# A change to a kernel

A Trainium2 kernel in raw Bass. Each change is traced through the code before it is run; then its result is given, and at the end why.

## The inputs

From the reference program:

~~~python
D_MODEL = 1024
BATCH = 1
SEQ = 512
DEPTH = 2
N_EVEN = (DEPTH + 1) // 2
N_ODD = DEPTH // 2
D_FF = 2816
MIX_WIDTH = D_MODEL
HALF = MIX_WIDTH // 2
CONV_WIDTH = 4
RG_WIDTH = HALF
RG_BLOCKS = 8
RG_BLK = RG_WIDTH // RG_BLOCKS
RG_C = 8.0
ML_HEADS = 4
ML_DH = HALF // ML_HEADS
ML_CHUNK = 64
ML_NORM_EPS = 1e-6
RK_WIDTH = HALF
RK_HEADS = 8
RK_DH = RK_WIDTH // RK_HEADS
RK_DECAY_LORA = 32
RK_A_LORA = 32
RK_G_LORA = 64
RK_NORM_EPS = 64e-5
GLA_HEADS = 4
GLA_DK = 64
GLA_DV = HALF // GLA_HEADS
GLA_GATE_LORA = 16
GLA_TAU = 16.0
GLA_CHUNK = 64
GLA_NORM_EPS = 1e-5
DEEPNORM_ALPHA = (2.0 * DEPTH) ** 0.25
DEEPNORM_BETA = (8.0 * DEPTH) ** -0.25
LN_EPS = 1e-5
EVEN_SIZES = (RG_WIDTH, RG_WIDTH, 2 * HALF, HALF, HALF, 2 * ML_HEADS)
EVEN_IN = sum(EVEN_SIZES)
RK_SIZES = (RK_WIDTH, RK_WIDTH, RK_WIDTH, RK_DECAY_LORA, RK_A_LORA, RK_G_LORA)
RK_IN = sum(RK_SIZES)
GLA_SIZES = (GLA_HEADS * GLA_DK, GLA_HEADS * GLA_DK, HALF, GLA_GATE_LORA, HALF)
GRID_W = 64
NA_KH = 8
def setup_inputs(seed=0):
    out = dict(first_inputs(seed))
    for name, value in second_inputs(seed + 1).items():
        if name != "x":
            out[name + "_2"] = value
    return out
def setup_inputs(seed=0):
    import zlib
    import numpy as np
    out = dict(_drawn_inputs(seed))
    spreads = {}
    factors = {'mem_norm_g_2': 2.716}
    for name, (base, spread) in spreads.items():
        noise = np.random.default_rng([zlib.crc32(name.encode()), seed]).standard_normal(out[name].shape)
        drawn = base * np.exp(spread * noise) if base else spread * noise
        out[name] = __import__('jax').numpy.asarray(drawn.astype(out[name].dtype))
    for name, factor in factors.items():
        out[name] = (out[name] * factor).astype(out[name].dtype)
    return out
~~~

## The kernel

This version passes the check below. Parts that the changes do not touch are left out, as marked.

~~~python
from contextlib import ExitStack, nullcontext
import numpy as np
import concourse.bass as bass
from concourse import mybir
from dataclasses import dataclass
F32 = mybir.dt.float32
F32R = mybir.dt.float32r
ALU = mybir.AluOpType
ACT = mybir.ActivationFunctionType
AX_X = mybir.AxisListType.X
P = 128
S = 512
# ... lines 13 to 35 left out
    def __init__(self, sem, base=PRIME):
        self.sem, self.base = sem, base
    def at(self, n):
        return self.base + n
# ... lines 40 to 62 left out
    at = 0
# ... lines 64 to 119 left out
    at, out = 0, {}
# ... lines 121 to 129 left out
        at = start[name]
# ... lines 131 to 192 left out
def program(nc, t):
# ... lines 194 to 197 left out
    with ctx:
# ... lines 199 to 242 left out
        bank_free = [signal("bank_free0"), signal("bank_free1")]
        dve_chain, act_chain = signal("dve_chain"), signal("act_chain")
# ... lines 245 to 250 left out
        attended, h_ready, y_ready, pair_ready = (signal(n) for n in ("attended", "h_ready", "y_ready", "pair_ready"))
# ... lines 252 to 311 left out
        def linear(pe, out, s, at, kts, hi, lo, first=True, last=True, group=True):
# ... lines 313 to 329 left out
        def stage_block(joined=False):
            if not joined:
                blocks.close()
                open_block[0] = blocks.enter_context(nc.Block())
            return nullcontext(open_block[0])
        def quarter(w, q):
            return w.rearrange("p (v c) -> p v c", v=2)[:, :, 256 * q:256 * q + 256]
        with stage_block() as block:
# ... lines 338 to 511 left out
        def centre_vector(dve, n, scale, b, before=BEFORE, shift=SHIFT):
# ... lines 513 to 623 left out
        def swiglu(l, which):
# ... lines 625 to 628 left out
            with scope:
# ... lines 630 to 641 left out
                with stage_block(True) as block:
# ... lines 643 to 789 left out
        def mixer_out(l, begun, rest, ready):
# ... lines 791 to 794 left out
            with scope:
# ... lines 796 to 806 left out
                with stage_block(True) as block:
# ... lines 808 to 893 left out
                def at(kb, *shape, rows=P):
                    n = int(np.prod(shape))
                    ap = arena[0:rows, kb * 256:kb * 256 + n]
                    return ap.rearrange("p (a b) -> p a b", b=shape[-1])
# ... lines 898 to 905 left out
        def even_project(n0, at, U, QK, O, VT, fr, rate, ucol):
# ... lines 907 to 915 left out
            with stage_block(True) as block:
# ... lines 917 to 922 left out
                def _(pe):
                    def chunk(i, u):
                        s = (n0 + u) % 2
                        pe.wait_ge(lo_ready.sem, i * 2 + (PRIME + n0 + u + 1))
                        pe.wait_ge(bank_free[u].sem, bank_free[u].at(0) + i)
# ... lines 928 to 936 left out
                    def turn_v():
                        pe.wait_ge(bank_free[0].sem, bank_free[0].at(4))
# ... lines 939 to 960 left out
                def _(act):
                    ch = Chain(act, act_chain)
                    split = ahead(split_hi, act, n0, n, 1)
                    def leave(j, out, k, f):
# ... lines 965 to 967 left out
                        ins.then_inc(bank_free[j % 2].sem, 1)
# ... lines 969 to 977 left out
                    for j in range(n):
# ... lines 979 to 987 left out
                        elif j == GATES:
# ... lines 989 to 991 left out
                            ins.then_inc(bank_free[j % 2].sem, 1)
                            act.wait_ge(bank_free[j % 2].sem, bank_free[j % 2].at(j // 2 + 1))
# ... lines 994 to 1035 left out
                        elif j >= OO:
                            if j == OO:
                                silu(6)
                                silu(7)
                                act.wait_ge(y_ready.sem, y_ready.at(4))
                            leave(j, O, 2 * (j - OO), ACT.Sigmoid)
                @block.vector
                def _(dve):
                    ch = Chain(dve, dve_chain)
                    split = ahead(split_lo, dve, n0, n, 1)
                    def causal_conv(j, out, k, name, tiles, done):
# ... lines 1047 to 1056 left out
                                ins = dve.scalar_tensor_tensor(out=o, in0=b(v)[:, 0:S - d], scalar=w(v, i), in1=o,
                                                               op0=ALU.mult, op1=ALU.add)
                                ch.add(ins)
                        ch.wait()
                        dve.sem_inc(done.sem, 2)
                        dve.sem_inc(bank_free[j % 2].sem, 1)
                    def rg_scan(k):
                        dve.wait_ge(gates_ready.sem, gates_ready.at(12 + k + 1))
                        ch.add(dve.tensor_scalar(E[:, k, :], E[:, k, :], -1.0, 1.0, ALU.mult, ALU.add))
                        ch.add(dve.tensor_tensor(I[:, k, :], I[:, k, :], R[:, k, :], ALU.mult))
                        ch.wait()
                        ch.add(dve.tensor_tensor_scan(U[:, k, :], E[:, k, :], I[:, k, :], 0.0, ALU.mult, ALU.add))
                        dve.wait_ge(bank_free[0].sem, bank_free[0].at(3))
                        ch.wait()
                        dve.tensor_tensor(U[:, k, :], U[:, k, :], RG[:, k, :], ALU.mult).then_inc(y_ready.sem, 1)
                    lead_vector(dve, n0)
                    for j in range(n):
                        if j > 1:
                            split(j // 2, j % 2)
                        if j < GATES:
                            causal_conv(j, U, 2 * j, "rg_conv", 4, u_ready)
                        if j == 1:
                            lam = cols[:, col_at["rg_lambda"]:col_at["rg_lambda"] + 4]
                            ch.add(dve.tensor_scalar(rate[:, 4:8], lam, -1.0, 0.0, ALU.mult, ALU.max))
                            dve.wait_ge(decay_ready.sem, decay_ready.at(1))
                            ch.wait()
                            ch.add(dve.tensor_tensor(rate[:, 0:4], rate[:, 0:4], rate[:, 4:8], ALU.add))
                            ch.wait()
                            ch.add(dve.tensor_scalar(rate[:, 4:8], rate[:, 0:4], -8.0, None, ALU.mult))
                            ch.wait()
                            dve.tensor_scalar(rate[:, 0:4], rate[:, 0:4], 4.0, None, ALU.mult).then_inc(inflow_ready.sem, 1)
                        elif j == RGG:
                            ch.add(dve.memset(fr[:, 5, :], 1.0))
                            dve.wait_ge(rows_ready.sem, rows_ready.at(1))
                            ch.add(dve.tensor_scalar(rows[:, 1, :], rows[:, 1, :], 0.0, None, ALU.min))
                            ch.wait()
                            ch.add(dve.tensor_tensor(fr[:, 0, :], rows[:, 1, :], fr[:, 0, :], ALU.subtract))
                            ch.wait()
                            ch.add(dve.tensor_tensor_scan(fr[:, 1, :], fr[:, 5, :], fr[:, 0, :], 0.0, ALU.mult, ALU.add))
                            ch.wait()
                            dve.tensor_tensor(fr[:, 2, :], rows[:, 0, :], fr[:, 1, :], ALU.subtract).then_inc(frame_ready.sem, 1)
                            dve.wait_ge(frame_ready.sem, frame_ready.at(1))
                            ch.add(dve.tensor_tensor_scan(fr[:, 3, :], fr[:, 2, :], fr[:, 2, :], 0.0, ALU.max, ALU.max))
                            ch.wait()
                            ch.add(dve.tensor_tensor(fr[:, 4, :], fr[:, 1, :], fr[:, 3, :], ALU.add))
                        elif j == VV:
                            dve.wait_ge(gates_ready.sem, gates_ready.at(4))
                            for k in range(4):
                                ch.add(dve.tensor_tensor(I[:, k, :], I[:, k, :], U[:, k, :], ALU.mult))
                        elif j == VV + 1:
                            dve.wait_ge(gates_ready.sem, gates_ready.at(12))
                            for k in range(4):
                                ch.add(dve.tensor_scalar(E[:, k, :], E[:, k, :], 1.0, None, ALU.add))
                            ch.wait()
                            for k in range(4):
                                ch.add(dve.tensor_tensor(I[:, k, :], I[:, k, :], E[:, k, :], ALU.mult))
                            for k in range(4):
                                ins = dve.tensor_tensor(E[:, k, :], TH[:, k, :], E[:, k, :], ALU.mult)
                            ins.then_inc(centred.sem, 1)
                            dve.wait_ge(centred.sem, centred.at(1))
                        if QKK <= j < OO:
                            causal_conv(j, QK, 2 * (j - QKK), "ml_conv", 8, qk_ready)
                            if j < QKK + 2:
                                rg_scan(2 * (j - QKK))
                                rg_scan(2 * (j - QKK) + 1)
                @block.gpsimd
                def _(pool):
                    lead_pool(pool)
            loads.advance(16)
            end_stage(bank_free0=7, bank_free1=6, psum_ready=4, act_chain=4, decay_ready=1, gates_ready=16, inflow_ready=1,
                      y_ready=4, u_ready=4, qk_ready=8, rows_ready=1, frame_ready=1, centred=1, vt_psum=NS + 1, vt_ready=NS,
                      dve_chain=6 * 8 + 3 + 6 + 4 + 8 + 4 * 3, **lead_counts())
        def mlstm(at, U, QK, O, VT, fr, ucol):
            H4, ST = 4, S // P
            scale = float(P) ** -0.5
            W = [at(56 + 8 * m, ST, S) for m in range(2)]
            EM = at(88, 2, S)
            H = at(8, 2, S)
            sq, rs = at(32, 2, S), at(36, 2, S)
            def span(st):
                return slice(st * P, S)
            def score_at(st):
                return bank[min(st, 2)][:, span(st)] if st < 3 else bank[2][:, 0:P]
            with stage_block() as block:
                @block.tensor
                def _(pe):
                    def frame(h):
                        pe.wait_ge(weight_arg.sem, weight_arg.at(h))
                        pe.wait_ge(floor_ready.sem, floor_ready.at(h))
                        pe.matmul(bank[6][:, :], const[f"pick{h}"][0:4], fr[:, 3, :], start=True, stop=True)
                        pe.matmul(bank[7][:, :], const[f"pick{h}"][0:4], fr[:, 4, :], start=True, stop=True)\
                            .then_inc(psum_ready.sem, 1)
                    def scores(h):
                        pe.wait_ge(inflow_ready.sem, inflow_ready.at(ST * h))
                        for st in range(ST):
                            mm = pe.matmul(score_at(st), QK[:, 4 + h, st * P:(st + 1) * P], QK[:, h, span(st)],
                                           start=True, stop=True)
                        mm.then_inc(score_ready.sem, 1)
                    def sums(h):
                        pe.wait_ge(h_ready.sem, h_ready.at(h))
                        for st in range(ST):
                            pe.wait_ge(masked.sem, masked.at(ST * h + st + 1))
                            pe.matmul(bank[4][:, span(st)], VT[:, st, h * P:(h + 1) * P], W[h % 2][:, st, span(st)],
                                      start=st == 0, stop=st == ST - 1)
                            mm = pe.matmul(bank[5][:, span(st)], const["ones"], W[h % 2][:, st, span(st)],
                                           start=st == 0, stop=st == ST - 1)
                        mm.then_inc(attended.sem, 1)
                    def mean(h):
                        pe.wait_ge(h_ready.sem, h_ready.at(h + 1))
                        pe.wait_ge(scale_ready.sem, scale_ready.at(2 * h - 1))
                        pe.matmul(bank[3][:, :], const["mean_p"], H[:, h % 2, :], start=True, stop=True).then_inc(mean_ready.sem, 1)
                    def variance(h):
                        pe.wait_ge(square_ready.sem, square_ready.at(h + 1))
                        pe.matmul(bank[3][:, :], const["mean_p"], sq[:, h % 2, :], start=True, stop=True).then_inc(square_used.sem, 1)
                    frame(0)
                    scores(0)
                    for h in range(H4 + 1):
                        if h:
                            mean(h - 1)
                        if h + 1 < H4:
                            frame(h + 1)
                        if h == H4:
                            pe.wait_ge(split_ready.sem, split_ready.at(4))
                            part_of_output(pe, c_next[0], 1, range(0, 4), True)
                        if h < H4:
                            sums(h)
                        if h:
                            variance(h - 1)
                        if h + 1 < H4:
                            scores(h + 1)
                        if h == H4 - 1:
                            pe.wait_ge(lo_ready.sem, PRIME + c_next[0] + 1)
                            pe.wait_ge(split_ready.sem, split_ready.at(4))
                            part_of_output(pe, c_next[0], 0, range(0, 4), True)
                @block.scalar
                def _(act):
                    def weights(h):
                        act.wait_ge(psum_ready.sem, psum_ready.at(h + 1))
                        act.wait_ge(h_ready.sem, h_ready.at(h - 1))
                        act.activation(EM[:, h % 2, :], bank[7][:, :], ACT.Exp, scale=-1.0).then_inc(floor_ready.sem, 1)
                        act.wait_ge(weight_arg.sem, weight_arg.at(h + 1))
                        for st in range(ST):
                            w = W[h % 2][:, st, span(st)]
                            ins = act.activation(w, w, ACT.Exp, scale=-1.0)
                        ins.then_inc(weight_ready.sem, 1)
                    def over_den(h):
                        e = EM[:, h % 2, :]
                        act.wait_ge(gates_ready.sem, gates_ready.at(h + 1))
                        act.activation(e, e, ACT.Ln).then_inc(decay_ready.sem, 1)
                        act.wait_ge(decay_ready.sem, decay_ready.at(2 * h + 1))
                        act.activation(e, e, ACT.Exp, scale=-1.0).then_inc(decay_ready.sem, 1)
                    def square(h):
                        act.wait_ge(centred.sem, centred.at(h + 1))
                        act.wait_ge(square_used.sem, square_used.at(h - 1))
                        act.activation(sq[:, h % 2, :], H[:, h % 2, :], ACT.Square).then_inc(square_ready.sem, 1)
                    def factor(h):
                        r = rs[:, h % 2, :]
                        act.wait_ge(square_used.sem, square_used.at(h + 1))
                        act.wait_ge(y_ready.sem, y_ready.at(h - 1))
                        act.activation(r, bank[3][:, :], ACT.Ln, bias=col("eps_ml")).then_inc(scale_ready.sem, 1)
                        act.wait_ge(scale_ready.sem, scale_ready.at(2 * h + 1))
                        act.activation(r, r, ACT.Exp, scale=-0.5).then_inc(scale_ready.sem, 1)
                    def round_y(h):
                        act.wait_ge(y_ready.sem, y_ready.at(h + 1))
                        act.activation(x_hi[:, 4 + h, :], H[:, h % 2, :], ACT.Copy).then_inc(rounded.sem, 1)
                    act.preload_act_table_set(LOG_EXP)
                    weights(0)
                    for k in range(4):
                        act.activation(x_hi[:, k, :], U[:, k, :], ACT.Copy).then_inc(x_ready.sem, 1)
                    for h in range(H4 + 1):
                        if h:
                            square(h - 1)
                        if h + 1 < H4:
                            weights(h + 1)
                        if h < H4:
                            over_den(h)
                        if h:
                            factor(h - 1)
                            round_y(h - 1)
                @block.vector
                def _(dve):
                    ch = Chain(dve, dve_chain)
                    def weight_args(h):
                        dve.wait_ge(psum_ready.sem, psum_ready.at(h + 1))
                        dve.wait_ge(attended.sem, attended.at(h - 1))
                        for st in range(ST):
                            ins = dve.tensor_scalar(W[h % 2][:, st, span(st)], bank[6][:, span(st)],
                                                    ucol[:, st * 4 + h:st * 4 + h + 1], 0.0, ALU.subtract, ALU.max)
                        ins.then_inc(weight_arg.sem, 1)
                    def weigh(h):
                        dve.wait_ge(score_ready.sem, score_ready.at(h + 1))
                        dve.wait_ge(weight_ready.sem, weight_ready.at(h + 1))
                        for st in range(ST):
                            w = W[h % 2][:, st, span(st)]
                            dve.scalar_tensor_tensor(out=w, in0=score_at(st), scalar=scale, in1=w, op0=ALU.mult, op1=ALU.mult)\
                                .then_inc(inflow_ready.sem, 1)
                    def denominator(h):
                        e = EM[:, h % 2, :]
                        dve.wait_ge(attended.sem, attended.at(h + 1))
                        dve.wait_ge(floor_ready.sem, floor_ready.at(h + 1))
                        ch.add(dve.tensor_tensor(e, bank[5][:, :], e, ALU.max))
                        ch.wait()
                        dve.scalar_tensor_tensor(out=e, in0=bank[5][:, :], scalar=-1.0, in1=e, op0=ALU.mult,
                                                 op1=ALU.max).then_inc(gates_ready.sem, 1)
                    def divide(h):
                        dve.wait_ge(decay_ready.sem, decay_ready.at(2 * h + 2))
                        dve.wait_ge(rest_ready.sem, rest_ready.at(h - 1))
                        dve.tensor_tensor(H[:, h % 2, :], bank[4][:, :], EM[:, h % 2, :], ALU.mult).then_inc(h_ready.sem, 1)
                    def centre(h):
                        hb = H[:, h % 2, :]
                        dve.wait_ge(mean_ready.sem, mean_ready.at(h + 1))
                        dve.tensor_tensor(hb, hb, bank[3][:, :], ALU.subtract).then_inc(centred.sem, 1)
                    def gate(h):
                        hb = H[:, h % 2, :]
                        dve.wait_ge(scale_ready.sem, scale_ready.at(2 * h + 2))
                        ch.add(dve.scalar_tensor_tensor(out=hb, in0=hb, scalar=col("ml_norm_g", h), in1=rs[:, h % 2, :],
                                                        op0=ALU.mult, op1=ALU.mult))
                        ch.wait()
                        dve.tensor_tensor(hb, hb, O[:, h, :], ALU.mult).then_inc(y_ready.sem, 1)
                    weight_args(0)
                    for h in range(H4 + 1):
                        if h < H4:
                            weigh(h)
                        if h:
                            centre(h - 1)
                        if h + 1 < H4:
                            weight_args(h + 1)
                        if h < H4:
                            denominator(h)
                            divide(h)
                        if h:
                            gate(h - 1)
                @block.gpsimd
                def _(pool):
                    for h in range(H4 + 1):
                        if h < H4:
                            for st in range(ST):
                                pool.wait_ge(inflow_ready.sem, inflow_ready.at(ST * h + st + 1))
                                d = W[h % 2][:, st, st * P:(st + 1) * P]
                                pool.affine_select(out=d, in_=d, pattern=[[1, P]], compare_op=ALU.is_ge, fill=0.0,
                                                   base=0, channel_multiplier=-1).then_inc(masked.sem, 1)
                            pool.wait_ge(x_ready.sem, x_ready.at(h + 1))
                            pool.tensor_tensor(x_lo[:, h, :], U[:, h, :], x_hi[:, h, :].bitcast(F32), ALU.subtract)\
                                .then_inc(split_ready.sem, 1)
                        if h:
                            pool.wait_ge(rounded.sem, rounded.at(h))
                            pool.tensor_tensor(x_lo[:, 3 + h, :], H[:, (h - 1) % 2, :], x_hi[:, 3 + h, :].bitcast(F32),
                                               ALU.subtract).then_inc(rest_ready.sem, 1)
            end_stage(psum_ready=H4, score_ready=H4, weight_arg=H4, weight_ready=H4, inflow_ready=ST * H4, floor_ready=H4,
                      masked=ST * H4, attended=H4, gates_ready=H4, decay_ready=2 * H4, h_ready=H4, mean_ready=H4, centred=H4,
                      square_ready=H4, square_used=H4, scale_ready=2 * H4, y_ready=H4, rounded=H4, x_ready=4, rest_ready=H4,
                      split_ready=4, dve_chain=2 * H4)
# ... lines 1309 to 1313 left out
                def at(kb, *shape, rows=P):
                    n = int(np.prod(shape))
                    ap = arena[0:rows, int(kb * 256):int(kb * 256) + n]
                    return ap if len(shape) == 1 else ap.rearrange("p (a b) -> p a b", b=shape[1])
# ... lines 1318 to 1325 left out
        def gla(n0, at, RK, one_less, OG, lora, scan_reset):
# ... lines 1327 to 1345 left out
            with stage_block(True) as block:
# ... lines 1347 to 1357 left out
                def _(pe):
                    def first_tile(j):
                        i, u, s = j // 2, j % 2, (n0 + j) % 2
                        pe.wait_ge(lo_ready.sem, PRIME + n0 + j + 1)
                        pe.wait_ge(bank_free[u].sem, bank_free[u].at(i))
# ... lines 1363 to 1368 left out
                    def gates():
                        pe.wait_ge(loads_done, loads.at(48))
                        pe.wait_ge(bank_free[0].sem, bank_free[0].at(1))
# ... lines 1372 to 1374 left out
                    def turn_v(b):
                        if b >= 2:
                            pe.wait_ge(gates_ready.sem, gates_ready.at(1))
                        pe.wait_ge(bank_free[0].sem, bank_free[0].at(2))
                        pe.wait_ge(bank_free[1].sem, bank_free[1].at(2))
# ... lines 1380 to 1451 left out
                def _(act):
                    ch = Chain(act, act_chain)
                    split = ahead(split_hi, act, n0, n, 1)
                    def leave(j):
# ... lines 1456 to 1463 left out
                        ins.then_inc(bank_free[j % 2].sem, 1)
# ... lines 1465 to 1509 left out
                def _(dve):
                    ch = Chain(dve, dve_chain)
# ... lines 1512 to 1518 left out
                    def shift(j):
# ... lines 1520 to 1530 left out
                        last.then_inc((bank_free[j % 2] if j else product_ready).sem, 1)
# ... lines 1532 to 1551 left out
                    for j in range(n):
# ... lines 1553 to 1571 left out
                        elif j == 4:
# ... lines 1573 to 1580 left out
                            dve.wait_ge(bank_free[0].sem, bank_free[0].at(3))
# ... lines 1582 to 1596 left out
            end_stage(bank_free0=6, bank_free1=5, product_ready=1, psum_ready=1, vt_psum=NB + 2, decay_ready=3,
                      vt_ready=NB + 2, score_ready=2, qk_ready=2, masked=2, state_ready=2 * NC, attended=H4, act_chain=2,
                      gates_ready=5, frame_ready=2, dve_chain=2 + 13 + 3, **lead_counts())
# ... lines 1600 to 1639 left out
        def rwkv_features(n0, at, RK, one_less, KD, BI, BV, GO, last, masks, kappa, lora, reset):
# ... lines 1641 to 1650 left out
            with stage_block() as block:
# ... lines 1652 to 1759 left out
                def _(dve):
                    ch = Chain(dve, dve_chain)
# ... lines 1762 to 1808 left out
            end_stage(rows_ready=4, gates_ready=4, psum_ready=4, square_ready=4, square_used=4, product_ready=4,
                      attended=4, h_ready=4, scale_ready=8, scaled=4, frame_ready=4, decay_ready=4, r_scaled=4, rest_ready=4, gate_psum=2, mem_scaled=KT, kv_used=MEMORY_AHEAD, dve_chain=4 * 3, act_chain=4 * 2)
        def rwkv_solve(at, KD, BI, BD, low, OG, GO):
# ... lines 1812 to 1830 left out
            with stage_block() as block:
                @block.sync
                def _(sp):
                    for ks, out in squares:
                        sp.dma_start(out, t["mem"][:, ks, :].rearrange("p k m -> p (k m)")).then_inc(mem_loaded, 16)
                    sp.wait_ge(dve_chain.sem, dve_chain.at(1))
# ... lines 1837 to 1918 left out
                def _(act):
# ... lines 1920 to 1924 left out
                    def factor(h):
                        r = rs[:, h % 2, :]
                        act.wait_ge(square_used.sem, square_used.at(h + 1))
                        act.wait_ge(y_ready.sem, y_ready.at(h - 1))
# ... lines 1929 to 1931 left out
                    def gain(h):
                        act.wait_ge(y_ready.sem, y_ready.at(h + 1))
# ... lines 1934 to 1948 left out
                    def memory_factor():
                        act.wait_ge(mean_ready.sem, mean_ready.at(H4 + 1))
                        act.wait_ge(y_ready.sem, y_ready.at(H4 - 1))
# ... lines 1952 to 1997 left out
                def _(pool):
                    for h in range(H4 + 1):
                        if h < H4:
# ... lines 2001 to 2003 left out
                            pool.tensor_tensor(OG[:, h, :], OG[:, h, :], GO[:, h, :], ALU.mult).then_inc(y_ready.sem, 1)
# ... lines 2005 to 2007 left out
                    pool.wait_ge(y_ready.sem, y_ready.at(H4))
                    pool.memset(BD[:, :, 0:C], 0.0).then_inc(pool_zero.sem, 1)
                @block.vector
                def _(dve):
                    ch = Chain(dve, dve_chain)
# ... lines 2013 to 2048 left out
            end_stage(mem_squared=3, z_ready=1, kv_used=KV - MEMORY_AHEAD, kv_values=DEPTH, kv_keys=DEPTH, pool_zero=1, inverse_ready=2, corner_ready=NB, corner_psum=4, corner_copied=2, masked=2 * NB, score_ready=2 * NB, columns_zero=1, dve_chain=2 + 2 * (C - 1), mean_ready=H4 + 2, centred=H4,
                      square_ready=H4, square_used=H4, scale_ready=2 * H4 + 2, y_ready=H4, h_ready=H4, rounded=H4, rest_ready=H4)
        def rwkv_chunks(at, RK, KD, BI, BV, BD, last, strict, incl, half_centre, lora):
# ... lines 2052 to 2074 left out
            with stage_block() as block:
                @block.tensor
                def _(pe):
# ... lines 2078 to 2118 left out
                    def front(b):
                        turn(b, 3)
                        pe.wait_ge(y_ready.sem, y_ready.at(b))
# ... lines 2122 to 2209 left out
                def _(act):
# ... lines 2211 to 2214 left out
                    def leave(b):
# ... lines 2216 to 2219 left out
                        ins.then_inc(y_ready.sem, 1)
                    def square(b):
                        act.wait_ge(y_ready.sem, y_ready.at(b + 1))
# ... lines 2223 to 2299 left out
                def _(dve):
                    ch = Chain(dve, dve_chain)
# ... lines 2302 to 2353 left out
            end_stage(y_ready=NB, score_ready=3 * NB, vt_psum=4 * NB, decay_ready=2 * NB, vt_ready=4 * NB,
# ... lines 2355 to 2357 left out
                      split_ready=NB, dve_chain=8 * NB)
# ... lines 2359 to 2365 left out
        def next_vector(dve, work, gain, l, acc, n0):
# ... lines 2367 to 2375 left out
            def gained(t, k):
                z = work[:, k, halves[t]]
                dve.scalar_tensor_tensor(out=z, in0=z, scalar=of_next(nb.gain, nb.layer, k), in1=FACTOR[:, halves[t]],
                                         op0=ALU.mult, op1=ALU.mult).then_inc(y_ready.sem, 1)
            def residual(t, k):
                x = X[:, k, halves[t]]
                dve.wait_ge(y_ready.sem, y_ready.at(t * KT + k + 1))
# ... lines 2383 to 2511 left out
        def next_counts(more=True):
# ... lines 2513 to 2518 left out
            else:
                counts["y_ready"] = n
# ... lines 2521 to 2528 left out
        def finish_scalar(act, work, n, b, squares=0, used=0):
# ... lines 2530 to 2610 left out
        def project_qkv(l, n0, n, Q, KM, VM, work, factor):
# ... lines 2612 to 2615 left out
            with stage_block(True) as block:
# ... lines 2617 to 2630 left out
                def _(pe):
                    def chunk(i, u, b, apart=False):
                        s = (n0 + u) % 2
                        pe.wait_ge(lo_ready.sem, i * 2 + (PRIME + n0 + u + 1))
                        if not apart:
                            pe.wait_ge(bank_free[u].sem, bank_free[u].at(0) + i)
# ... lines 2637 to 2655 left out
                def _(dve):
                    split = ahead(split_lo, dve, n0, n, 1)
                    next_vector(dve, work, "g_pre_mix_2", l, acc, n0)
                    for j in range(n):
                        if j > 1:
                            split(j // 2, j % 2)
                        if j == 0:
                            dve.wait_ge(scale_ready.sem, scale_ready.at(2))
                        dve.wait_ge(chunk_used.sem, PRIME + n0 + j + 1)
                        for v in range(2):
                            out, b, f = Q[:, 2 * j + v, :], bank[(THIRD if j == 2 else 2 * (j % 2)) + v][:, :], factor[:, :]
                            if 2 * j + v in by_column:
                                out = out.rearrange("p (c r) -> p r c", r=8)
                                b, f = (ap.rearrange("p (r c) -> p r c", r=8) for ap in (b, f))
                            ins = dve.tensor_tensor(out, b, f, ALU.mult)
                        ins.then_inc(bank_free[j % 2].sem, 1)
                @block.gpsimd
                def _(pool):
                    if post[0] is None:
                        half_part_sum(pool, norm[0], 1)
            loads.advance(32)
            end_stage(bank_free0=(n + 1) // 2, bank_free1=n // 2, **next_counts())
        def attend(l, Q, KM, VM, o_hi, o_lo, work, factor):
            NP, NG = KT // 2, 12
            g0 = c_next[0]
            b0 = g0 + NG
            n1 = b0 + NP
            c_next[0] = n1 + NP
            pairs_ = [("d", 0, r) for r in range(4)]
            pairs_ += [("a", hp, y) for hp in range(3) for y in range(2)]
            pairs_ += [("m", hp, y) for hp in range(2) for y in range(2)]
            N2, ND, NA = len(pairs_), 4, 6
            NU = N2 + ND
            first_col = (0, 8, 24, 32)
            ident = const["identity"]
            turned = (2, 3, 4, 5, 2, 3, 4, 5, 2)
            NT, STEPS, AFTER, END = len(turned), 3 * KT * KT, 6, 2 * N2 + 2
            def unit(p, d=0):
                return 2 * p + d if p < ND else ND + p
            def parts(p):
                return 1 if p < ND else 2
            def width(p):
                return 768 if p < ND else 512
            def steps_by(h):
                return NT + (STEPS - AFTER - NT) * (h + 1) // END
            def tiles_ending(h):
                lo_, hi_ = (0 if h < 0 else steps_by(h - 1)), (STEPS if h >= END else steps_by(h))
                return [k for k in range(3 * KT) if lo_ < KT * (k + 1) <= hi_]
            def chunks_ending(h):
                return [k // 2 for k in tiles_ending(h) if k % 2]
            def at_chunk(step, eng, c):
                if c < n_chunks:
                    step(eng, c - c % 2, 0, c % 2, plan[c][1])
            with ExitStack() as scope:
                nb = PostNorm("g_post_mix_2", l, (4, 5), (None, n1 + NP - 1), 1 - (post[0] or norm[0]).p,
                              (None, (wide(o_hi, 1), wide(o_lo, 0)), work), n1, False)
                VB = sb(f"t{l}_vb", [P, 3, 4, P], F32, scope)
                VA = sb(f"t{l}_va", [P, 8, 384], F32, scope)
                flat = lambda ap: ap.rearrange("p a b -> p (a b)")
                SC = flat(work[:, 0:6, :]).rearrange("p (x s) -> p x s", s=768)
                PT = flat(Q[:, VALUES_A:VALUES_A + 6, :]).rearrange("p (x s) -> p x s", s=768)
                bias = [flat(work[:, 6:8, :])[:, 0:768], flat(stats[:, :, :])[:, 0:768]]
                small = flat(stats[:, :, :])[:, 768:832]
                mg, part, rest = (work[:, k:k + 2, :] for k in (0, 2, 4))
                hi, lo = x_parts()
                G = [X[:, k, :] for k in range(KT)] + [Q[:, QB + k, :] for k in range(6)]
                G += [VB[:, k, :, :].rearrange("p a b -> p (a b)") for k in range(3)]
                G += [Q[:, QA + k, :] for k in range(6)] + [work[:, 6, :]]
                IN_X, IN_B, IN_V, IN_A = 0, KT, KT + 6, KT + 9
                branch_banks = ((4, 5, 6), (7, 2, 3))
                OUT_BANKS = (0, 1, 4, 5)
                branch_tiles = (range(0, 3), range(3, 4), range(4, 6))
                half = [slice(64 * r, 64 * r + 64) for r in range(2)]
                def sums_of(p, r):
                    at, n = 8 * ((2 * p + r) % 8), parts(p)
                    return small[:, at:at + n], small[:, at + 2:at + 2 + n]
                def into(o, p):
                    kind, hp, y = pairs_[p]
                    if kind == "d":
                        return o[:, 3, y::4]
                    if kind == "m":
                        return o[:, 4 + hp, 256 * y:256 * y + 256]
                    return o[:, hp, :].rearrange("p (r c) -> p c r", r=8)[:, 32 * y:32 * y + 32, :]
                def value_bank(p):
                    kind = pairs_[p][0]
                    if kind == "a":
                        return bank[4][:, 0:256].rearrange("p (c r) -> p c r", r=8)
                    return bank[4][:, 0:P if kind == "d" else 256]
                with stage_block() as block:
                    @block.sync
                    def _(sp):
                        at_chunk(fetch, sp, g0 + 2)
                        at_chunk(fetch, sp, g0 + 3)
                        for h in range(-1, END + 1):
                            for c in chunks_ending(h):
                                at_chunk(fetch, sp, g0 + c + 4)
                        for j in range(2 * NP - 2):
                            at_chunk(fetch, sp, b0 + j + 4)
                            if j == 1:
                                sp.wait_ge(y_ready.sem, y_ready.at(3))
                                sp.dma_start(X[:, :, :], x_kept).then_inc(x_back.sem, 16)
                        sp.wait_ge(x_back.sem, x_back.at(16))
                    @block.tensor
                    def _(pe):
                        def gate_steps(lo_, hi_):
                            for q in range(lo_, hi_):
                                k, kt = q // KT, q % KT
                                c = g0 + k // 2
                                if kt == 0:
                                    if k % 2 == 0:
                                        pe.wait_ge(lo_ready.sem, PRIME + c + 1)
                                    if k >= 2:
                                        pe.wait_ge(gates_ready.sem, gates_ready.at(k - 1))
                                mm = linear(pe, bank[6 + k % 2][:, :], c % 2, (k % 2 * KT + kt) * P, [kt], hi, lo,
                                            first=kt == 0, last=kt == KT - 1)
                                if kt == KT - 1:
                                    mm.then_inc((chunk_used if k % 2 else gate_psum).sem, 1)
                        def turn_values(n):
                            if n >= 4:
                                pe.wait_ge(vt_ready.sem, vt_ready.at(n - 3))
                            for j in range(4):
                                if n < 3:
                                    src = Q[:, VALUES_B, j * P:(j + 1) * P] if n == 0 else Q[:, VALUES_B + n, j::4]
                                else:
                                    tt = 4 * ((n - 3) % 2) + j
                                    at = 8 * first_col[tt // 2] + P * (tt % 2)
                                    src = Q[:, VALUES_A + (n - 3) // 2, at:at + P]
                                mm = pe.transpose(bank[turned[n]][:, j * P:(j + 1) * P], src, ident)
                            mm.then_inc(vt_psum.sem, 1)
                        def scores(p, d=0):
                            kind, hp, y = pairs_[p]
                            u = unit(p, d)
                            if u:
                                pe.wait_ge(score_ready.sem, score_ready.at(2 * u))
                            for v in range(2):
                                for r in range(2):
                                    f = half[r]
                                    if kind == "d" and not d:
                                        if v:
                                            continue
                                        out, q, k = slice(0, S), Q[f, QB, y::4], Q[f, KB, :]
                                    elif kind == "d":
                                        out, q, k = slice(v * P, (v + 1) * P), Q[f, QB + 1 + v, y::4], Q[f, KB + 1 + v, y::4]
                                    else:
                                        n = 2 * y + v
                                        out, tok = slice(v * 256, (v + 1) * 256), slice(n * P, (n + 1) * P)
                                        if kind == "a":
                                            at = 8 * first_col[n]
                                            q, k = Q[f, QA + hp, tok], Q[f, KA + hp, at:at + 256]
                                        else:
                                            q, k = Q[f, QM + hp, tok], KM[f, hp, :]
                                    mm = pe.matmul(bank[r][:, out], q, k, start=True, stop=True)
                            mm.then_inc(psum_ready.sem, 1)
                        def turn(p):
                            pe.wait_ge(scaled.sem, scaled.at(2 * p + 2))
                            if p:
                                pe.wait_ge(u_ready.sem, u_ready.at(p))
                            else:
                                pe.wait_ge(vt_ready.sem, vt_ready.at(NT))
                            for r in range(2):
                                for j in range(width(p) // P):
                                    out = bank[2 + r][:, j * P:(j + 1) * P] if j < 4 else \
                                        bank[5][:, 256 * r + (j - 4) * P:256 * r + (j - 3) * P]
                                    mm = pe.transpose(out, SC[:, 2 * (p % 2) + r, j * P:(j + 1) * P], ident)
                            mm.then_inc(masked.sem, 1)
                        def values(p):
                            kind, hp, y = pairs_[p]
                            pe.wait_ge(u_ready.sem, u_ready.at(p + 1))
                            pe.wait_ge(o_ready.sem, o_ready.at(p))
                            n = width(p) // P
                            for j in range(n):
                                for r in range(2):
# ... lines 2828 to 2902 left out
                    def _(act):
# ... lines 2904 to 2936 left out
                        def round_(n):
                            act.wait_ge(y_ready.sem, y_ready.at(n + 1))
# ... lines 2939 to 2984 left out
                    def _(dve):
                        ch = Chain(dve, dve_chain)
# ... lines 2987 to 3063 left out
                        def join(n):
# ... lines 3065 to 3067 left out
                            dve.tensor_tensor(mg[:, v, :], mg[:, v, :], rest[:, v, :], ALU.add).then_inc(y_ready.sem, 1)
# ... lines 3069 to 3137 left out
                end_stage(vt_psum=NT, vt_ready=NT, score_ready=2 * NU, psum_ready=NU, u_ready=N2, masked=N2, attended=N2,
                          top_ready=2 * N2, weight_ready=2 * N2, scaled=2 * N2, y_ready=KT, o_rounded=N2,
                          o_ready=N2, gate_psum=3 * KT // 2, gates_ready=3 * KT, act_ready=KT, branch_ready=NP, rounded=KT,
                          split_ready=KT, frame_ready=NP - 1, pair_ready=KT, state_ready=KT, h_ready=KT, dve_chain=2 * N2, **FINISH)
                post[0] = nb
        def conv_ffn(l, work):
# ... lines 3144 to 3146 left out
            with ExitStack() as scope:
# ... lines 3148 to 3160 left out
                with stage_block(True) as block:
# ... lines 3162 to 3331 left out
        def finish(work):
            nb = post[0]
            with stage_block(True) as block:
# ... lines 3335 to 3361 left out
        work = sb("work", [P, KT, S])
# ... lines 3363 to 3370 left out
        at = 64 * (b % 2)
# ... lines 3372 to 3382 left out
        at = np.broadcast_to(kr - r + 7, seen.shape), np.where(seen, key - col + 15, 0)
# ... lines 3384 to 3422 left out
~~~

## The check

Each version is built for the chip and then run in the instruction-level simulator with its race detector on. The run must end, and the outputs must be finite and agree with the reference within bounds. A version can fail by a data race, a semaphore race, a deadlock, NaN or inf, wrong values, a read of memory that it has not written, or a refusal by the build. The simulator fills memory that was never written with NaN and refuses most reads of bytes that still belong to an earlier tile. The race detector takes semaphore waits and drains, with what follows from them, as order. Queue order serves between TensorE's matmuls and transposes, except in the row-tile case below; on another engine it does not order a compute instruction's write after an earlier compute instruction's read, whatever the distance. It also counts as data races, when nothing orders them, two engines on one PSUM bank and 32-partition quadrant, reads included; two matmuls from different row tiles of one tiling mode into one bank and quadrant; and two Pool instructions in which different Q7 cores both read or both write the same 16 partitions, the cores being counted from each operand's start partition. A wait on an engine's compute instruction covers its earlier compute instructions. Most reads of SBUF or PSUM bytes last written under another tensor's name are refused, padding included.

## Change 1, to the kernel above

~~~diff
--- before.py
+++ after.py
@@ -2741,7 +2741,7 @@
                     if kind == "a":
                         return bank[4][:, 0:256].rearrange("p (c r) -> p c r", r=8)
                     return bank[4][:, 0:P if kind == "d" else 256]
-                with stage_block() as block:
+                with stage_block(True) as block:
                     @block.sync
                     def _(sp):
                         at_chunk(fetch, sp, g0 + 2)
~~~

### Trace

1. The diff has one hunk. In `attend`, `with stage_block() as block:` becomes `with stage_block(True) as block:`. No operand, bank, shape, count or increment changes. The stage boundary between `project_qkv` and `attend` changes for all engines.

2. What the argument does: `if not joined: blocks.close(); open_block[0] = blocks.enter_context(nc.Block())`, then `return nullcontext(open_block[0])`. Before, the open block was closed and a new one entered. Now the five queues of `attend` are appended to the block that `project_qkv` was using. Whatever meeting of engines the close supplied is gone, so each crossing needs its order from a semaphore wait or a drain, or from what follows from them.

3. Are the semaphore numbers broken? `at(n)` returns `self.base + n`, and `end_stage(bank_free0=(n + 1) // 2, bank_free1=n // 2, **next_counts())` names the stage's counts. This call is the same in either mode, and stages such as `project_qkv` already run joined. Targets keep their values, so no wait becomes unreachable through the counts. No deadlock follows from this.

4. Last writers of Q: in `project_qkv`, DVE runs `ins = dve.tensor_tensor(out, b, f, ALU.mult)` for v = 0, 1 into `Q[:, 2 * j + v, :]`, then `ins.then_inc(bank_free[j % 2].sem, 1)`. It reads banks 0 and 1 for even j, banks 2 and 3 for odd j, and the THIRD pair for j = 2. For j = 0 it fills Q tiles 0 and 1; for j = n-1, tiles 2n-2 and 2n-1.

5. Which of these does PE wait for inside `project_qkv`? `pe.wait_ge(bank_free[u].sem, bank_free[u].at(0) + i)` before chunk (i, u) asks for i earlier evacuations. At i = 0 that is none. At the last i, it leaves the evacuation belonging to that chunk unwaited. The final DVE evacuations of both parities are thus outstanding when PE's queue reaches `attend`, and only the old close ordered them.

6. First PE work available in `attend`: `turn_values(n)` has `if n >= 4: pe.wait_ge(vt_ready.sem, vt_ready.at(n - 3))`. For n = 0 it reads `Q[:, VALUES_B, j * P:(j + 1) * P]` and writes bank 2; n = 1 writes bank 3; n = 2 and 3 write banks 4 and 5. None waits in its body. At n = 4 the wait is vt_ready 1, and at n = 8 it is 5, both internal to this stage.

7. `scores(0)`: u = 0, so `if u:` is skipped. It reads `Q[f, QB, y::4]` and `Q[f, KB, :]`, and writes banks 0 and 1. For unit u = 7 the wait is score_ready 14. The first unit has neither a wait for Q nor one for the evacuation of banks 0 and 1.

8. Could `gate_steps` supply the order? It waits `lo_ready.sem, PRIME + c + 1` with c = g0 at q = 0. If the increment comes from a DVE split placed after the last evacuation, it would cover the evacuations, since a wait on an engine's compute instruction covers its earlier compute instructions. The order of the PE calls stands in lines 2828 to 2902, which are left out. The helper alone cannot protect transposes issued before it.

9. Would queues or hardware hide the overlap? The Trainium skill, "PSUM — Partial Sum Buffer", states that PE writing while VectorE reads one bank and quadrant is a collision, not arbitration. PE queue order says nothing about DVE. Banks 0 to 3 are shared by both stages, so PSUM adds a second exposure beside Q.

10. Other crossings. `G` starts with `X[:, k, :]`, so the gates overwrite X, which is restored later from `x_kept`. The copy out must finish before the first overwrite. `bias` lies in `work` and `stats`, while the previous stage runs `next_vector(dve, work, ...)` and Pool runs `half_part_sum`. `SC` and `small` reuse the same tensors across engines. SP's first printed lines are fetches; the producers of these buffers are in left-out lines, so each remains a question rather than a proven fault.

11. Does the printed `attend` carry a substitute? Its `end_stage` list has no bank_free, and none of its printed waits names bank_free or loads. Its helpers are guarded only from their second use onward, the form of a stage that starts after a meeting of all engines.

12. Weighing: counts and space stay sound, so build refusal or hang is unlikely. The bytes of Q, X, work and banks 0 to 3 cross the boundary, and the first transposes or scores have no printed wait on their evacuation. The expected first report is unordered access, most likely PE against the final DVE evacuations. The residual doubt is step 8's hidden ordering through lo_ready.

Verdict before the run: it fails with a data race (chance of passing: 14 in 100).

### Result

The version failed with a data race.

~~~text
RaceCondition: Single-core race (core 0)
WRITE(work) without proper synchronization with prior op READ(f11_g_hi) which is PE instruction #10005, but this WRITE is only synchronized with PE instructions through #9993. The current op is SDMA packets on SWDGE queue 0 (qPoolDynamic) engines 0,1,2,3,4,5,6,7,8,9,10,11,12,13,14,15 (#0 on engine 0).
Prior Instruction I-11075 :  PE Matmult out=[dt.float32@bank5_set+256:[[512, 128], [1, 256]]] in=[dt.float32r@f11_g_hi_set+1792:[[11264, 128], [1, 256]], dt.float32r@w_lo_set+2432:[[4096, 128], [1, 128]]] start_tensor_calc=False stop_tensor_calc=False tile_size=(128, 128) tile_position=(0, 0) 
Current Instruction I-14731 :  PL DMACopy out=[dt.float32@work_set+3072:[[4096, 128], [1, 512]]] in=[dt.float32@in_dilated_set:[[768, 128], [1, 512]]] queue=qPoolDynamic mode=Copy oob_is_err=True cce_op=AluOpType.bypass single_packet=False ant_dge_precooked=False  update:S[bias_loaded0]+=16
~~~

## Trying a fix

The current instruction is a Pool DMA into `work_set+3072`. Rows of `work` hold 4096 elements, so 3072 = 6 * 512 is tile 6, the start of `bias[0]`. The prior one is PE #10005, a matmul into `bank5_set+256` that reads `f11_g_hi`, which the report treats as the same memory; it likely belongs to a feed-forward stage before `project_qkv`. Pool is ordered only behind PE #9993, because `stage_block(True)` removed the close. Pool's printed part of `project_qkv` waits for nothing when `post[0]` is set. Pool must wait past PE's old reads. The last `bank_free` increments supply this: DVE issues them after `chunk_used`, behind all earlier PE matmuls. DVE, PE and ACT need the same crossing, for Q, the banks and their own old reads; PE also waits for `loads_done`.

~~~diff
--- before.py
+++ after.py
@@ -2670,8 +2670,12 @@
                             ins = dve.tensor_tensor(out, b, f, ALU.mult)
                         ins.then_inc(bank_free[j % 2].sem, 1)
+                    dve.wait_ge(bank_free[0].sem, bank_free[0].at((n + 1) // 2))
+                    dve.wait_ge(bank_free[1].sem, bank_free[1].at(n // 2))
                 @block.gpsimd
                 def _(pool):
                     if post[0] is None:
                         half_part_sum(pool, norm[0], 1)
+                    pool.wait_ge(bank_free[0].sem, bank_free[0].at((n + 1) // 2))
+                    pool.wait_ge(bank_free[1].sem, bank_free[1].at(n // 2))
             loads.advance(32)
             end_stage(bank_free0=(n + 1) // 2, bank_free1=n // 2, **next_counts())
@@ -2758,4 +2762,7 @@
                     @block.tensor
                     def _(pe):
+                        pe.wait_ge(loads_done, loads.at(0))
+                        pe.wait_ge(bank_free[0].sem, bank_free[0].at(0))
+                        pe.wait_ge(bank_free[1].sem, bank_free[1].at(0))
                         def gate_steps(lo_, hi_):
                             for q in range(lo_, hi_):
@@ -2935,4 +2942,6 @@
                                 ins = act.activation(G[3 * n + x], G[3 * n + x], ACT.Sigmoid, bias=col("b_gate_2", l * 24 + x * KT + n))
                             ins.then_inc(act_ready.sem, 1)
+                        act.wait_ge(bank_free[0].sem, bank_free[0].at(0))
+                        act.wait_ge(bank_free[1].sem, bank_free[1].at(0))
                         def round_(n):
                             act.wait_ge(y_ready.sem, y_ready.at(n + 1))
~~~

Pool can issue the bias DMA only after DVE's last evacuations of both parities, hence after PE #10005. PE's first transposes and scores wait for the same evacuations. The waits add no increments, so the `end_stage` counts stay, and their targets are reached before `attend` starts. The main risk is another crossing in left-out lines, such as the copy of X into `x_kept` under its own semaphore, or a semaphore race. A misread base in `loads.at(0)` is a smaller one. Chance of passing: 62 in 100.

The patched version passed the check.

The run shows that with all the added waits the reported race is gone; that Pool's wait for the last `bank_free` increments is the one that orders the bias DMA is read from the code, for no wait was tested alone. That reading rests on left-out lines too: PE's increments of `chunk_used`, the matmul that is PE #10005, and the place in `attend` where Pool issues the DMA. The patched version was not run on a chip. It cures the reported race and keeps the joined block, giving up overlap of that DMA, PE's first transposes and ACT's work behind its wait with the last evacuations. The reported pair needs less: Pool has only to wait past PE #10005. The try's sentence that DVE, PE and ACT need the same crossing is not shown by either run. The `loads_done` wait and the ACT wait's place, behind left-out lines 2904 to 2936, were guesses.

## Why change 1 failed

The deciding rule is the checker's: engines on different queues are ordered only by waits and drains, and by what follows from them. Before the change the closed block in front of `attend` protected these bytes.

It is a chip rule too. The Trainium skill's architecture page says that engines run in parallel and synchronise only through semaphores, and its DMA page says that DMA engines wait on none. A chip could overwrite matmul operands that are still being read (not run).

The trace in hindsight. Step 2 decided it: the lost close removes the order between engines. The pair reported was not the favoured one, PE against the last DVE evacuations, but Pool's DMA against an older PE read. Step 10 named `bias` in `work` but left it a question and missed the overlap with `f11_g_hi`.

Step 11 is false where it says "guarded only from their second use onward". `turn_values` first waits at n = 4, its fifth call, while `turn` waits for `scaled.at(2)` at p = 0 and `gate_steps` waits on `lo_ready` at q = 0.

Steps 8 and 10 rested on left-out lines. The failing run does not settle whether `lo_ready` orders the evacuations in step 8, and neither does the pass, since the patched version has PE wait on `bank_free` explicitly.

To carry over. When a block close between stages is removed, follow each engine's accesses until a wait orders them, DMAs on a nearly idle queue included, against every earlier conflicting user of those bytes under any tensor name.
